# A change to a kernel

A Trainium2 kernel in raw Bass. Each change is traced through the code before it is run; then its result is given, and at the end why.

## The inputs

From the reference program:

~~~python
D_MODEL = 1024
BATCH = 1
SEQ = 256
DEPTH = 1
CTX_LEN = 256
GRID_W = 64
POOL_WINDOWS = (2, 4, 8, 16)
POOL_GROUPS = len(POOL_WINDOWS)
POOL_GROUP_DIM = 128
POOL_WIDTH = POOL_GROUPS * POOL_GROUP_DIM
GLA_HEADS = 4
GLA_DK = D_MODEL // 2
GLA_DV = D_MODEL
GLA_HK = GLA_DK // GLA_HEADS
GLA_HV = GLA_DV // GLA_HEADS
GLA_GATE_RANK = 16
GLA_GATE_NORMALIZER = 16.0
GLA_CHUNK = 64
N_BRANCHES = 2
IN_WIDTHS = (POOL_WIDTH, GLA_DK, GLA_DK, GLA_DV, GLA_DV, N_BRANCHES * D_MODEL, 2 * GLA_GATE_RANK)
IN_SPLITS = tuple(int(s) for s in np.cumsum(IN_WIDTHS)[:-1])
D_IN = int(sum(IN_WIDTHS))
N_GROUPS = 4
EXPERTS_PER_GROUP = 8
N_EXPERTS = N_GROUPS * EXPERTS_PER_GROUP
TOP_K_IN_GROUP = 2
D_EXPERT = D_MODEL // 2
MOD_CHUNKS = 6
EPS = 1e-6
DEPTH_2 = 2
CHUNK = 64
RMS_EPS = 1e-6
DN_WIDTH = D_MODEL // 2
DN_DHEAD = 128
DN_HEADS = DN_WIDTH // DN_DHEAD
DN_CONV = 4
SA_WIDTH = D_MODEL // 4
SA_DHEAD = 64
SA_HEADS = SA_WIDTH // SA_DHEAD
SA_DKV = SA_DHEAD
IDX_HEADS = 4
def setup_inputs(seed=0):
    out = dict(first_inputs(seed))
    for name, value in second_inputs(seed + 1).items():
        if name != "x":
            out[name + "_2"] = value
    return out
def setup_inputs(seed=0):
    import zlib
    import numpy as np
    out = dict(_drawn_inputs(seed))
    spreads = {}
    factors = {'router_grp_b': 8.0,
     'router_exp_b': 4.342,
     'hg_lb_2': 8.0,
     'hg_norm_2': 10.397,
     'gla_onorm_g': 2.914,
     'dn_norm_2': 5.892,
     'g_ffn_post_2': 3.044}
    for name, (base, spread) in spreads.items():
        noise = np.random.default_rng([zlib.crc32(name.encode()), seed]).standard_normal(out[name].shape)
        drawn = base * np.exp(spread * noise) if base else spread * noise
        out[name] = jnp.asarray(drawn.astype(out[name].dtype))
    for name, factor in factors.items():
        out[name] = (out[name] * factor).astype(out[name].dtype)
    return out
~~~

## The kernel

This version passes the check below. Parts that the changes do not touch are left out, as marked.

~~~python
from contextlib import ExitStack
import numpy as np
import concourse.bass as bass
from concourse import mybir
ALU = mybir.AluOpType
ACT = mybir.ActivationFunctionType
F32 = mybir.dt.float32
I32 = mybir.dt.int32
AX = mybir.AxisListType
P = 128
D = 1024
T = 256
KT = D // P
TT = T // P
# ... lines 15 to 24 left out
GH = 4
GDK = 512
# ... lines 27 to 34 left out
DNH = 4
# ... lines 36 to 38 left out
SAD = 64
TOPK = 64
HG = 256
D_FF = 2816
FFT = D_FF // P
FFN_CONV = 3
LAYERS = 2
U0, Q0, K0, V0, G0, GT0, LR0 = 0, 512, 1024, 1536, 2560, 3584, 5632
AQ0, AK0, AV0, AZ0, AB0, BQ0, BK0, BV0, BQI0, BKI0, BWI0, CQ0, CI0 = (
# ... lines 48 to 60 stand in the diff
    r, c = i[:, None], i[None, :]
    same = (r // CH) == (c // CH)
    parts = {
# ... lines 64 to 91 left out
    offs, arrs, at = {}, [], 0
# ... lines 93 to 100 left out
ROWS_B = [("g_mix_pre_2", 8), ("g_mix_post_2", 8), ("g_ffn_pre_2", 8), ("g_ffn_post_2", 8), ("dn_conv_2", 48),
          ("dn_norm_2", 1), ("hg_norm_2", 1), ("hg_lb_2", 2)]
NA = sum(n for _, n in ROWS_A)
NB = sum(n for _, n in ROWS_B)
NC3 = FFN_CONV * 2 * FFT
NC_HEAD = P - NB
LCOLS = NB + NC3
def row_at(rows, name):
    at = 0
    for n, k in rows:
        if n == name:
            return at
        at += k
    raise KeyError(name)
def build(nc, W, out):
    offs, _ = constants()
    ctx = ExitStack()
    with ctx:
# ... lines 119 to 126 left out
        def C(name):
            a, n = offs[name]
            return cst[:, a:a + n]
        ring = sb("ring", [P, 6, SLAB])
        colsA = sb("colsA", [P, NA])
        colsL = sb("colsL", [P, 2, LCOLS])
        logs = sb("logs", [P, 2, 8])
# ... lines 134 to 139 left out
        xT = sb("xT", [P, KT, T])
# ... lines 141 to 154 left out
        PS = ctx.enter_context(nc.psum_tensor("PS", [P, 8, 512], F32))
# ... lines 156 to 170 left out
        out_done = sem("out_done")
        psum_full = sem("psum_full")
        psum_free = [sem(f"psum_free{b}") for b in range(8)]
        idle = sem("idle")
        stages = [psum_full, *psum_free, idle, *ll]
        def S(name):
            if name not in sems:
                stages.append(sem(name))
            return sems[name]
        class Phase:
            def __init__(self, base=0):
                self.units, self.base, self.n, self.layer = [], base, 8 - base, 0
            def bank(self, pe, key):
                u = len(self.units)
                b = self.base + u % self.n
                self.units.append((self.layer, key))
                if u >= self.n:
                    pe.wait_ge(psum_free[b], u // self.n)
                return b
            def read(self, eng, key):
# ... lines 191 to 200 stand in the diff
            def __init__(self, eng, name):
# ... lines 202 to 210 left out
        out_T = out.rearrange("a t d -> (a t) d")
# ... lines 212 to 287 left out
        hT = A3.take(KT, T)
        cat = A3.take(KT, T)
        sc3 = A3.take(KT, T)
        cs = A3.take(12, T)
        sz = A3.take(DNH, T)
        eG = A3.take(DNH, T)
        DT = A3.take(DNH, TT, P)
# ... lines 295 to 314 left out
        cf = X3.take(2, T)
# ... lines 316 to 336 left out
        TK = Area(tok, 120)
        ab = TK.take(TT, 8)
        beta, gt, zt, Gc, eGc, eRc, bG = (TK.take(TT, 4) for _ in range(7))
# ... lines 340 to 343 left out
        gated = A3.view[:, 4096:4096 + FFT * T].rearrange("p (f t) -> p f t", f=FFT)
        gcv = A3.view[:, 10240:10240 + 2048].rearrange("p (b j t) -> p b j t", b=2, j=4)
        fT = A3.view[:, 12288:12288 + 2048].rearrange("p (k t) -> p k t", k=KT)
# ... lines 347 to 353 stand in the diff
        def ffn_tap(j, f):
            at = NB + j * 2 * FFT + f
            return colsL[:, ph3.layer, at:at + 1]
        PARAMS = []
        at = 0
# ... lines 359 to 363 left out
        for l in range(LAYERS):
            at = 0
# ... lines 366 to 421 left out
        where3 = {(n, j): i for i, (n, j, _) in enumerate(SL3)}
        loads3, total3 = [], [0, 0, 0]
        for i, (_, _, parts) in enumerate(SL3):
            total3[i % 3] += 16 * len(parts)
            loads3.append(total3[i % 3])
        last_unit3 = {}
# ... lines 428 to 432 left out
        def _(pe):
            mm = nc.tensor.matmul
            def tiles(ph, key, parts, K, start=0):
                b = ph.bank(pe, key)
                for place, lhsT, rhs in parts:
                    for k in range(K):
                        last = mm(PS[:, b, place] if not isinstance(place, tuple) else PS[place[0], b, place[1]],
                                  lhsT(k), rhs(k), start=(k == 0), stop=(k == K - 1))
                last.then_inc(psum_full, 1)
# ... lines 442 to 448 left out
            nc.tensor.transpose(PS[:, b, 0:16], rowsA[0:16, :], C("ident")[0:16, 0:16]).then_inc(psum_full, 1)
# ... lines 450 to 460 left out
            nc.tensor.transpose(PS[:, b, 0:NA], rowsA[:, :], C("ident")[0:NA, 0:NA]).then_inc(psum_full, 1)
# ... lines 462 to 474 left out
                    last = nc.tensor.transpose(PS[:, 0, f * P:(f + 1) * P], mrow[:, f * P:(f + 1) * P], C("ident"))
# ... lines 476 to 482 left out
            def when_ready(counts, view):
                seen = set()
                def rows(k):
                    if k not in seen:
                        seen.add(k)
                        for name, n in counts(k):
                            pe.wait_ge(S(name), n)
                    return view(k)
                return rows
# ... lines 492 to 506 left out
                nc.tensor.transpose(PS[:, b, l * LCOLS:l * LCOLS + P], rowsB[:, l, :], C("ident"))
# ... lines 508 to 694 left out
                    last = nc.tensor.transpose(PS[:, 4, f * P:(f + 1) * P], hidt[:, f * P:(f + 1) * P], C("ident"))
# ... lines 696 to 740 left out
            half = lambda i: slice(i * T, (i + 1) * T)
            def slab3(name, j=0, k=KT, n=512):
                i = where3[(name, j)]
                pe.wait_ge(ll[i % 3], total3[i % 3] * ph3.layer + loads3[i])
                return ring[:, i % 3, 0:k * n].rearrange("p (k n) -> p k n", k=k)
            def by_feature(w, key, c0, ntile, rhs, K=KT):
# ... lines 747 to 761 stand in the diff
                    last = nc.tensor.transpose(PS[:, b, i * P:(i + 1) * P], v, C("ident"))
                last.then_inc(psum_full, 1)
# ... lines 764 to 782 stand in the diff
                tiles(ph3, "wi", [(slice(t * 4, t * 4 + 4), *by_tok(w, BWI0 - BQI0, 4, t)) for t in range(TT)], KT)
                last_unit3[where3[("bi", 0)]] = "wi"
                for key in (("qi", 0), "ki"):
                    ph3.freed(pe, key)
                at = lambda t: slice(t * P, (t + 1) * P)
# ... lines 788 to 793 left out
                    pairs_by_rows("is", qi, kii, t)
# ... lines 795 to 801 stand in the diff
                w = slab3("cqf")
                by_feature(w, "cq", 0, 2, h)
                by_feature(w, "cf", 256, 2, h)
# ... lines 805 to 824 left out
                at = lambda t: slice(t * P, (t + 1) * P)
# ... lines 826 to 934 left out
                for g in range(2):
                    b = ph3.bank(pe, ("oa", g))
                    first = True
                    for i in range(2):
                        f = 2 * g + i
                        for t in range(TT):
                            mm(PS[:, b, i * T + t * P:i * T + (t + 1) * P], u[:, t, f, :], QK[:, f, t, :], start=first,
                               stop=False, skip_group_check=True)
                            first = False
# ... lines 944 to 971 left out
                pe.wait_ge(S("oa_ready"), due("oa_ready", 1))
                waited = []
                def mixers(k):
                    if k == 6 and not waited:
# ... lines 976 to 1014 stand in the diff
            sp.dma_start(cst[:, 0:early], W["consts"][:, 0:early]).then_inc(consts_in, 16)
            for s, name in enumerate(("ctx", "x")):
                sp.dma_start(xraw[:, s, :, :], W[name][0].rearrange("(t p) d -> p t d", p=P)).then_inc(x_in, 16)
# ... lines 1018 to 1049 left out
            first = {s: (src, k) for s, src, k in expert_weights(0)}
# ... lines 1051 to 1066 left out
            for l in range(LAYERS):
                ph3.layer = l
                for i, (name, j, parts) in enumerate(SL3):
                    if l or i >= 3:
# ... lines 1071 to 1074 left out
                        else:
                            sp.wait_ge(S("down_read"), due("down_read", SL3[before][1] + 1))
                        ph3.layer = l
                    for q, (wn, r0, r1, c0, c1, o) in enumerate(parts):
                        k, n = (r1 - r0) // P, c1 - c0
# ... lines 1080 to 1088 stand in the diff
            link = Chain(act, "act_step")
# ... lines 1090 to 1250 left out
            v2 = lambda v: v.rearrange("p (j t) -> p j t", j=2)
            link = Chain(act, "act_step")
            for l in range(LAYERS):
                ph3.layer = l
                def rs3(view, n, key, width=T):
                    b = ph3.read(act, key)
                    return rsqrt_mean(view, n, PS[:, b, 0:width], b, lambda e: ph3.freed(e, key))
                def rs3_all(view, parts):
                    for i, (n, key) in enumerate(parts):
                        b = ph3.read(act, key)
                        A(view[:, i * 512:(i + 1) * 512], PS[:, b, :], ACT.Ln, scale=1.0 / n, bias=C("eps"))\
                            .then_inc(psum_free[b], 1)
                    for n, key in parts:
                        ph3.freed(act, key)
                    return A(view, view, ACT.Exp, scale=-0.5)
# ... lines 1266 to 1281 stand in the diff
                b = ph3.read(act, "bv")
                A(vtk, PS[:, b, 0:TT * SAD].rearrange("p (t n) -> p t n", t=TT), ACT.Copy).then_inc(psum_free[b], 1)
# ... lines 1284 to 1289 left out
                for t in range(TT):
                    for par in range(2):
                        if t:
                            act.wait_ge(S("relu_used"), due("relu_used", par + 1))
# ... lines 1294 to 1317 stand in the diff
                b = ph3.read(act, "ci")
                A(cit, PS[:, b, :].rearrange("p (t n) -> p t n", t=TT), ACT.Copy).then_inc(psum_free[b], 1)
# ... lines 1320 to 1348 left out
                A(sc3[:, 0:4, :], cat[:, 0:4, :], ACT.Square).then_inc(S("oa_squares"), 1)
                rs3_all(fT[:, 0:4, :].rearrange("p k t -> p (k t)"), [(P, ("oam", g)) for g in range(2)])\
                    .then_inc(S("oam_ready"), 1)
                evac("oc", cat[:, 6:8, :])
# ... lines 1353 to 1379 stand in the diff
# ... lines 1380 to 1390 left out
            V.tensor_tensor(sqb[:, :, T:2 * T], xT[:, :, :], xT[:, :, :], ALU.mult).then_inc(S("squares"), 1)
# ... lines 1392 to 1688 left out
            v2 = lambda v: v.rearrange("p (j t) -> p j t", j=2)
# ... lines 1690 to 1709 stand in the diff
                per_head = lambda v: v.rearrange("p t h -> p h t").unsqueeze(3).broadcast_to([P, DNH, TT, P])
                V.tensor_copy(gx, per_head(gt)).then_inc(S("gx_ready"), 1)
                V.tensor_copy(bx, per_head(beta)).then_inc(S("gx_ready"), 1)
# ... lines 1713 to 1762 left out
                conv_tiles(1, "ak")
# ... lines 1764 to 1774 stand in the diff
                link(V.tensor_copy(Gc, G4[:, 0]))
                V.tensor_tensor(eRc, G4[:, 1], Gc, ALU.subtract).then_inc(psum_free[b], 1)
                ph3.freed(dve, "G")
                dve.sem_inc(S("Gc_ready"), 1)
                for g in range(2):
                    b = ph3.read(dve, ("Gb", g))
                    for i in range(2):
                        for t in range(TT):
                            o = (2 * i + t) * P
# ... lines 1784 to 1792 stand in the diff
                for g in range(2):
# ... lines 1794 to 1808 left out
                dve.sem_inc(S("MT_ready"), 1)
# ... lines 1810 to 1827 left out
                    V.tensor_tensor(kd[:, t], p3, h3(eRc[:, t]), ALU.mult).then_inc(S("kvb_ready"), 1)
                    V.tensor_tensor(kb[:, t], p3, h3(bG[:, t]), ALU.mult).then_inc(psum_free[b], 1)
                    ph3.freed(dve, ("kt", t))
                    dve.sem_inc(S("kvb_ready"), 1)
# ... lines 1832 to 1836 left out
                    dve.sem_inc(S("kvb_ready"), 1)
# ... lines 1838 to 1853 left out
                for lv in range(1, 6):
# ... lines 1855 to 1860 left out
                    for g in range(2):
                        if lv < 5:
                            ph3.freed(dve, ("XZ", lv, g))
# ... lines 1864 to 1870 stand in the diff
                link(ins)
# ... lines 1872 to 1882 left out
                V.tensor_scalar(args[:, 0:2, 0, :], args[:, 0:2, 0, :], 0.0, None, ALU.min).then_inc(S("hg_args"), 1)
# ... lines 1884 to 1939 left out
                ins.then_inc(S("Sh_ready"), 1)
                dve.wait_ge(S("oam_ready"), due("oam_ready", 1))
                link(V.scalar_tensor_tensor(cat[:, 0:4, :], cat[:, 0:4, :], cl("dn_norm_2"), fT[:, 0:4, :], ALU.mult, ALU.mult))
                V.tensor_tensor(cat[:, 0:4, :], cat[:, 0:4, :], sz, ALU.mult).then_inc(S("oa_ready"), 1)
# ... lines 1944 to 1965 stand in the diff
                        .then_inc(S("gated"), 1)
                for j in range(FFT // 2):
                    if j >= 2:
                        dve.wait_ge(S("gated"), due("gated", j - 1))
                    for v in range(2):
                        b = ph3.read(dve, ("up", j, v))
                        conv([gcv[:, j % 2, 2 * v + i, :] for i in range(2)], [PS[:, b, i * T:(i + 1) * T] for i in range(2)],
                             [[ffn_tap(q_, FFT * v + 2 * j + i) for q_ in range(FFN_CONV)] for i in range(2)])[-1]\
                            .then_inc(psum_free[b], 1)
                        ph3.freed(dve, ("up", j, v))
# ... lines 1976 to 1986 stand in the diff
# ... lines 1987 to 2026 left out
                nc.gpsimd.tensor_tensor(eR, eR, kc, ALU.mult).then_inc(S("kdec_ready"), 1)
# ... lines 2028 to 2051 left out
~~~

## The check

Each version is built for the chip and then run in the instruction-level simulator with its race detector on. The run must end, and the outputs must be finite and agree with the reference within bounds. A version can fail by a data race, a semaphore race, a deadlock, NaN or inf, wrong values, a read of memory that it has not written, or a refusal by the build. The simulator fills memory that was never written with NaN and refuses most reads of bytes that still belong to an earlier tile.

## Change 1, to the kernel above

~~~diff
--- before.py
+++ after.py
@@ -48,13 +48,16 @@
     0, 512, 1024, 1536, 2048, 2056, 2312, 2376, 2440, 2696, 2760, 2764, 3276)
 SLAB = 4096
 PER_LAYER = {
-    "AT_ready": 2, "B_ready": 12, "DT_arg": 2, "DT_exp": 1, "Gc_ready": 1, "MT_ready": 1, "Sh_ready": 1, "X0T_ready": 2,
-    "alog_exp": 1, "beta_ready": 1, "conv_ready": 2, "down_read": 5, "eGc_ready": 2, "fg_ready": 1, "g_ready": 1,
-    "gated": 11, "gelu_ready": 11, "gx_ready": 2, "h_ready3": 16, "hg_args": 1, "hg_exp": 3, "kdec_ready": 1,
-    "kvb_ready": 6, "l2_ready": 1, "lf_ready": 1, "oa_ready": 1, "oa_squares": 1, "oam_ready": 2, "oc_ready": 1,
+    "decay_exps": 4,
+    "qkv_steps": 3,
+    "dt_steps": 3,
+    "AT_ready": 2, "B_ready": 12, "DT_arg": 2, "Gc_ready": 1, "MT_ready": 1, "Sh_ready": 1, "X0T_ready": 2,
+    "conv_ready": 2, "down_read": 4, "down_first": 4, "first_copied": 4, "fg_ready": 1, "g_ready": 1,
+    "gated": 11, "gelu_ready": 11, "gx_ready": 2, "h_ready3": 32, "hg_args": 1, "hg_exp": 3, "kdec_ready": 1,
+    "kvb_ready": 6, "oa_ready": 1, "oa_squares": 1, "oam_ready": 2, "oc_ready": 1,
     "oc_squares": 1, "p_arg": 2, "p_exp": 2, "p_ready": 2, "qdec2_ready": 1, "qdec_ready": 1, "qk_levels": 2,
-    "qk_normed": 2, "qk_squares": 1, "relu_used": 4, "rs_ready": 4, "softplus": 1, "sq_f": 8, "sq_x2": 4, "v_silu": 1,
-    "x_new": 4, "zt_ready": 1,
+    "qk_normed": 2, "relu_used": 4, "rs_ready": 8, "sq_f": 12, "sq_x2": 8, "summed": 4,
+    "x_new": 8, "zt_ready": 1,
 }
 def constants():
     i = np.arange(P)
@@ -191,10 +194,14 @@
                 u = self.units.index((self.layer, key))
                 eng.wait_ge(psum_full, u + 1)
                 return self.base + u % self.n
+            def place(self, key):
+                return self.base + self.units.index((self.layer, key)) % self.n
             def freed(self, eng, key):
                 u = self.units.index((self.layer, key))
                 eng.wait_ge(psum_free[self.base + u % self.n], u // self.n + 1)
         ph1, ph2, ph3 = Phase(1), Phase(4), Phase()
+        def th(t):
+            return slice(t * P, (t + 1) * P)
         def due(name, n=1):
             return PER_LAYER[name] * ph3.layer + n
         class Chain:
@@ -347,7 +354,7 @@
         fsq = A3.view[:, 14336:14336 + 2048].rearrange("p (k t) -> p k t", k=KT)
         rs = A3.view[:, 16384:16384 + 256]
         rsb = A3.view[:, 14336:14336 + 2048]
-        outt = fT.rearrange("p k t -> p (k t)").rearrange("p (t d) -> p t d", t=TT)
+        outt = sc3.rearrange("p k t -> p (k t)").rearrange("p (t d) -> p t d", t=TT)
         def cl(name, j=0, n=1):
             a = row_at(ROWS_B, name) + j
             return colsL[:, ph3.layer, a:a + n]
@@ -747,15 +754,15 @@
                 for g in range(0, ntile, 2):
                     tiles(ph3, (key, g // 2), [(half(i), lambda k, f=g + i: w[:, k, c0 + f * P:c0 + (f + 1) * P], rhs)
                                                for i in range(2)], K)
-            def square_sums(key, src, waits):
-                b = ph3.bank(pe, key)
+            def half_sums(b, n, src, t, ready):
                 for k in range(KT):
-                    if k in waits:
-                        waits[k]()
-                    last = mm(PS[:, b, half(0)], C("ones"), src[:, k, :], start=(k == 0), stop=(k == KT - 1))
-                last.then_inc(psum_full, 1)
-            def stage(name, n=1):
-                return lambda: pe.wait_ge(S(name), due(name, n))
+                    for name, count in ready(k):
+                        pe.wait_ge(S(name), count)
+                    last = mm(PS[:, b, n * P:(n + 1) * P], C("ones"), src[:, k, th(t)], start=(k == 0), stop=(k == KT - 1))
+                last.then_inc(S("summed") if n else psum_full, 1)
+            def when_new(name, first, per=4):
+                counts = [due(name, first + k // per) for k in range(KT)]
+                return lambda k: ((name, counts[k]),) if k % per == 0 else ()
             def turn(key, parts):
                 b = ph3.bank(pe, key)
                 for i, v in enumerate(parts):
@@ -764,19 +771,57 @@
             for l in range(LAYERS):
                 ph3.layer = l
                 h = lambda k: hT[:, k, :]
-                square_sums("ms0", sc3, {0: stage("sq_x2", -1), 4: stage("sq_x2", 0)} if l else {})
+                if l == 0:
+                    b = ph3.bank(pe, "ms0")
+                    for k in range(KT):
+                        last = mm(PS[:, b, half(0)], C("ones"), sc3[:, k, :], start=(k == 0), stop=(k == KT - 1))
+                    last.then_inc(psum_full, 1)
                 w = slab3("b", n=BQI0 - AB0)
                 def by_tok(w, c0, n, t):
                     return (lambda k: hT[:, k, t * P:(t + 1) * P], lambda k: w[:, k, c0:c0 + n])
-                first = when_ready(lambda k: (("h_ready3", due("h_ready3", k + 1)),), h)
-                tiles(ph3, "ab", [(slice(t * 8, t * 8 + 8), lambda k, t=t: first(k)[:, t * P:(t + 1) * P],
-                                   lambda k: w[:, k, 0:8]) for t in range(TT)], KT)
-                by_feature(w, "bq", BQ0 - AB0, 2, h)
-                twice = lambda w, c0: [((slice(i * 64, i * 64 + 64), half(0)), lambda k: w[:, k, c0:c0 + 64], h)
-                                       for i in range(2)]
-                tiles(ph3, "bk", twice(w, BK0 - AB0), KT)
-                tiles(ph3, "bv", [(slice(t * SAD, (t + 1) * SAD), *by_tok(w, BV0 - AB0, SAD, t)) for t in range(TT)], KT)
-                last_unit3[where3[("b", 0)]] = "bv"
+                def twice(w, c0):
+                    return [((slice(i * 64, i * 64 + 64), half(0)), lambda k: w[:, k, c0:c0 + 64], h) for i in range(2)]
+                ready = [when_ready(lambda k, t=t: (("h_ready3", due("h_ready3", KT * t + k + 1)),),
+                                    lambda k, t=t: hT[:, k, th(t)]) for t in range(TT)]
+                def token_part(b, c0, n, o, t, last_part):
+                    for k in range(KT):
+                        last = mm(PS[:, b, o + t * n:o + (t + 1) * n], ready[t](k), w[:, k, c0:c0 + n], start=(k == 0),
+                                  stop=(k == KT - 1))
+                    if last_part:
+                        last.then_inc(psum_full, 1)
+                def bq_part(b, t):
+                    for i in range(2):
+                        c0 = BQ0 - AB0 + i * P
+                        for k in range(KT):
+                            last = mm(PS[:, b, i * T + t * P:i * T + (t + 1) * P], w[:, k, c0:c0 + P], ready[t](k),
+                                      start=(k == 0), stop=(k == KT - 1))
+                    if t:
+                        last.then_inc(psum_full, 1)
+                def bk_part(b, t):
+                    for i in range(2):
+                        c0 = BK0 - AB0
+                        for k in range(KT):
+                            last = mm(PS[i * 64:i * 64 + 64, b, th(t)], w[:, k, c0:c0 + 64], ready[t](k),
+                                      start=(k == 0), stop=(k == KT - 1))
+                    if t:
+                        last.then_inc(psum_full, 1)
+                b_ab = ph3.bank(pe, "ab")
+                token_part(b_ab, 0, 8, 0, 0, False)
+                if l:
+                    tail_sums[0]()
+                b_bq = ph3.bank(pe, ("bq", 0))
+                bq_part(b_bq, 0)
+                b_bv = ph3.bank(pe, "bv")
+                token_part(b_bv, BV0 - AB0, SAD, 0, 0, False)
+                if l:
+                    tail_sums[1]()
+                b_bk = ph3.bank(pe, "bk")
+                bk_part(b_bk, 0)
+                token_part(b_ab, 0, 8, 0, 1, True)
+                bq_part(b_bq, 1)
+                token_part(b_bv, BV0 - AB0, SAD, 0, 1, True)
+                bk_part(b_bk, 1)
+                last_unit3[where3[("b", 0)]] = "bk"
                 w = slab3("bi", n=CQ0 - BQI0)
                 by_feature(w, "qi", 0, 2, h)
                 tiles(ph3, "ki", twice(w, BKI0 - BQI0), KT)
@@ -795,7 +840,7 @@
                 for name in ("aq", "ak", "av"):
                     by_feature(slab3(name), name, 0, 4, h)
                     last_unit3[where3[(name, 0)]] = (name, 1)
-                pe.wait_ge(S("qk_squares"), due("qk_squares", 1))
+                pe.wait_ge(S("qkv_steps"), due("qkv_steps", 1))
                 for g in range(4):
                     tiles(ph3, ("l2", g), [(half(i), lambda k: C("ones"), lambda k, f=2 * g + i: sc3[:, f, :])
                                            for i in range(2)], 1)
@@ -976,39 +1021,103 @@
                         pe.wait_ge(S("oc_ready"), due("oc_ready", 1))
                         waited.append(k)
                     return cat[:, k, :]
+                def out_unit(t, j, between=None):
+                    w = slab3("out", j)
+                    b = ph3.bank(pe, ("out", t, j))
+                    for i in range(4):
+                        if i == 2 and between:
+                            between()
+                        for k in range(KT):
+                            last = mm(PS[:, b, th(i)], w[:, k, th(i)], mixers(k)[:, th(t)], start=(k == 0),
+                                      stop=(k == KT - 1))
+                    last.then_inc(psum_full, 1)
+                out_unit(0, 0)
+                out_unit(0, 1)
+                bs = ph3.bank(pe, ("middle_sums", 0))
+                out_unit(1, 0, lambda: half_sums(bs, 0, fsq, 0, when_new("sq_f", 1)))
+                out_unit(1, 1, lambda: half_sums(bs, 1, sc3, 0, when_new("sq_x2", 1)))
+                bs1 = ph3.bank(pe, ("middle_sums", 1))
                 for j in range(2):
-                    by_feature(slab3("out", j), ("out", j), 0, 4, mixers)
-                    last_unit3[where3[("out", j)]] = (("out", j), 1)
-                square_sums("ms1", fsq, {2 * g: stage("sq_f", g + 1) for g in range(4)})
-                square_sums("ms2", sc3, {0: stage("sq_x2"), 4: stage("sq_x2", 2)})
-                second = when_ready(lambda k: (("h_ready3", due("h_ready3", KT + k + 1)),), h)
+                    last_unit3[where3[("out", j)]] = ("out", 1, j)
+                second = [when_ready(lambda k, t=t: (("h_ready3", due("h_ready3", (2 + t) * KT + k + 1)),),
+                                     lambda k, t=t: hT[:, k, th(t)]) for t in range(TT)]
+                def up_slab(j):
+                    slab3("up", j)
+                    return ring[:, where3[("up", j)] % 3, :].rearrange("p (v k n) -> p v k n", v=2, k=KT)
+                def up_part(b, j, v, t):
+                    w2 = up_slab(j)
+                    for i in range(2):
+                        for k in range(KT):
+                            last = mm(PS[:, b, i * T + t * P:i * T + (t + 1) * P], w2[:, v, k, th(i)], second[t](k),
+                                      start=(k == 0), stop=(k == KT - 1))
+                    if t:
+                        last.then_inc(psum_full, 1)
+                early = []
+                for j in range(2):
+                    for v in range(2):
+                        early.append((ph3.bank(pe, ("up", j, v)), j, v))
+                        up_part(*early[-1], 0)
+                        if (j, v) == (0, 0):
+                            half_sums(bs1, 0, fsq, 1, when_new("sq_f", 3))
+                        elif (j, v) == (1, 0):
+                            half_sums(bs1, 1, sc3, 1, when_new("sq_x2", 3))
+                for b, j, v in early:
+                    up_part(b, j, v, 1)
+                for j in range(2, FFT // 2):
+                    w2 = up_slab(j)
+                    for v in range(2):
+                        tiles(ph3, ("up", j, v), [(half(i), lambda k, i=i: w2[:, v, k, i * P:(i + 1) * P], h)
+                                                  for i in range(2)], KT)
                 for j in range(FFT // 2):
-                    w = slab3("up", j)
-                    w2 = ring[:, where3[("up", j)] % 3, :].rearrange("p (v k n) -> p v k n", v=2, k=KT)
-                    for v in range(2):
-                        tiles(ph3, ("up", j, v), [(half(i), lambda k, i=i: w2[:, v, k, i * P:(i + 1) * P], second)
-                                                  for i in range(2)], KT)
                     last_unit3[where3[("up", j)]] = ("up", j, 1)
-                banks = [ph3.bank(pe, ("down", g)) for g in range(4)]
-                for j in range(0, FFT, 4):
-                    kk_ = min(4, FFT - j)
-                    w = slab3("down", j // 4, kk_, D)
-                    pe.wait_ge(S("gated"), due("gated", min(j + 4, FFT) // 2))
+                bt = ph3.bank(pe, ("end_sums", 0))
+                banks = [ph3.bank(pe, ("down", g)) for g in range(3)]
+                if l + 1 == LAYERS:
+                    b_out = [ph3.bank(pe, ("xo", 0, g)) for g in range(2)]
+                banks.append(ph3.bank(pe, ("down", 3)))
+                for j in range(0, 16, 4):
+                    w = slab3("down", j // 4, 4, D)
+                    pe.wait_ge(S("gated"), due("gated", (j + 4) // 2))
                     for f in range(KT):
-                        for k in range(kk_):
+                        for k in range(4):
                             last = mm(PS[:, banks[f // 2], half(f % 2)], w[:, k, f * P:(f + 1) * P], gated[:, j + k, :],
-                                      start=(f % 2 == 0 and j + k == 0), stop=(f % 2 == 1 and j + k == FFT - 1),
-                                      skip_group_check=True)
-                            if j + k == FFT - 1 and f % 2 == 1:
-                                last.then_inc(psum_full, 1)
-                    if j + 4 < FFT:
-                        last.then_inc(S("down_read"), 1)
-                last_unit3[where3[("down", (FFT - 1) // 4)]] = ("down", 3)
-                square_sums("ms3", fsq, {2 * g: stage("sq_f", g + 5) for g in range(4)})
-            for t in range(TT):
-                for g in range(2):
-                    pe.wait_ge(S("x_new"), due("x_new", 3 + g))
-                    turn(("xo", t, g), [xT[:, 4 * g + k, t * P:(t + 1) * P] for k in range(4)])
+                                      start=(f % 2 == 0 and j + k == 0), stop=False, skip_group_check=True)
+                    last.then_inc(S("down_read"), 1)
+                rest = [(slab3("down", k // 4, min(4, FFT - 4 * (k // 4)), D), k) for k in range(16, FFT)]
+                pe.wait_ge(S("gated"), due("gated", FFT // 2))
+                def down_part(f, t):
+                    for w, k in rest:
+                        last = mm(PS[:, banks[f // 2], (f % 2) * T + t * P:(f % 2) * T + (t + 1) * P],
+                                  w[:, k % 4, th(f)], gated[:, k, th(t)], start=False, stop=(k == FFT - 1),
+                                  skip_group_check=True)
+                    if f % 2:
+                        last.then_inc(psum_full if t else S("down_first"), 1)
+                def out_turned(t, g, b):
+                    pe.wait_ge(S("x_new"), due("x_new", 5 + 2 * t + g))
+                    for k in range(4):
+                        last = nc.tensor.transpose(PS[:, b, th(k)], xT[:, 4 * g + k, th(t)], C("ident"))
+                    last.then_inc(psum_full, 1)
+                for f in range(KT):
+                    down_part(f, 0)
+                bt1 = ph3.bank(pe, ("end_sums", 1))
+                for f in range(KT):
+                    if f % 2 == 0:
+                        pe.wait_ge(S("first_copied"), due("first_copied", f // 2 + 1))
+                    down_part(f, 1)
+                    if f == 0:
+                        half_sums(bt, 0, fsq, 0, when_new("sq_f", 5, 2))
+                    if f == 5 and l + 1 < LAYERS:
+                        half_sums(bt, 1, sc3, 0, when_new("sq_x2", 5))
+                    if f == 6 and l + 1 == LAYERS:
+                        for g in range(2):
+                            out_turned(0, g, b_out[g])
+                for j in (4, 5):
+                    last_unit3[where3[("down", j)]] = ("down", 3)
+                tail_sums = [lambda b=bt1, r=when_new("sq_f", 9, 2): half_sums(b, 0, fsq, 1, r),
+                             lambda b=bt1, r=when_new("sq_x2", 7): half_sums(b, 1, sc3, 1, r)]
+            tail_sums[0]()
+            for g in range(2):
+                out_turned(1, g, ph3.bank(pe, ("xo", 1, g)))
         @block.sync
         def _(sp):
             early = offs["one"][0] + 1
@@ -1080,9 +1189,10 @@
                         base = q * k * n if len(parts) > 1 else 0
                         sp.dma_start(ring[:, i % 3, base:base + k * n].rearrange("p (k n) -> p k n", k=k),
                                      lw(wn, l, r0, r1, c0, c1)).then_inc(ll[i % 3], 16)
-            sp.wait_ge(S("out_copied"), 4)
-            sp.dma_start(out_T.rearrange("(t p) d -> p t d", p=P), outt).then_inc(out_done, 16)
-            sp.wait_ge(out_done, 16)
+            for t in range(TT):
+                sp.wait_ge(S("out_copied"), 2 * t + 2)
+                sp.dma_start(out_T[t * P:(t + 1) * P, :], outt[:, t, :]).then_inc(out_done, 16)
+            sp.wait_ge(out_done, 32)
         @block.scalar
         def _(act):
             A = nc.scalar.activation
@@ -1266,16 +1376,20 @@
                 def evac(key, dst, fn=ACT.Copy, **kw):
                     b = ph3.read(act, key)
                     A(dst, v2(PS[:, b, :]), fn, **kw).then_inc(psum_free[b], 1)
-                rs3(rs, D, "ms0").then_inc(S("rs_ready"), 1)
+                if l == 0:
+                    b = ph3.read(act, "ms0")
+                    link(A(rs, PS[:, b, 0:T], ACT.Ln, scale=1.0 / D, bias=C("eps")))
+                    A(rs, rs, ACT.Exp, scale=-0.5).then_inc(S("rs0_ready"), 1)
+                    act.sem_inc(psum_free[b], 1)
                 b = ph3.read(act, "ab")
                 A(ab, PS[:, b, 0:16].rearrange("p (t n) -> p t n", t=TT), ACT.Copy).then_inc(psum_free[b], 1)
                 ph3.freed(act, "ab")
-                A(beta, ab[:, :, 0:4], ACT.Sigmoid).then_inc(S("beta_ready"), 1)
+                A(beta, ab[:, :, 0:4], ACT.Sigmoid).then_inc(S("dt_steps"), 1)
                 log_exp_table()
                 act.wait_ge(S("zt_ready"), due("zt_ready", 1))
-                A(logs[:, l, 0:4], logs[:, l, 0:4], ACT.Exp).then_inc(S("alog_exp"), 1)
+                A(logs[:, l, 0:4], logs[:, l, 0:4], ACT.Exp).then_inc(S("dt_steps"), 1)
                 link(A(eRc, eRc, ACT.Exp))
-                A(eRc, eRc, ACT.Ln, bias=C("one")).then_inc(S("softplus"), 1)
+                A(eRc, eRc, ACT.Ln, bias=C("one")).then_inc(S("dt_steps"), 1)
                 evac(("bq", 0), qb)
                 b = ph3.read(act, "bk")
                 A(kbb, PS[:, b, 0:T], ACT.Copy).then_inc(psum_free[b], 1)
@@ -1294,24 +1408,24 @@
                         evac(("is", t, par), relu[:, par], ACT.Relu)
                 act.wait_ge(S("conv_ready"), due("conv_ready", 1))
                 link(A(cs[:, 0:8, :], cs[:, 0:8, :], ACT.Silu))
-                A(sc3[:, :, :], cs[:, 0:8, :], ACT.Square).then_inc(S("qk_squares"), 1)
+                A(sc3[:, :, :], cs[:, 0:8, :], ACT.Square).then_inc(S("qkv_steps"), 1)
                 act.wait_ge(S("conv_ready"), due("conv_ready", 2))
-                A(cs[:, 8:12, :], cs[:, 8:12, :], ACT.Silu).then_inc(S("v_silu"), 1)
+                A(cs[:, 8:12, :], cs[:, 8:12, :], ACT.Silu).then_inc(S("qkv_steps"), 1)
                 log_exp_table()
-                rs3_all(rsb, [(1.0, ("l2", g)) for g in range(4)]).then_inc(S("l2_ready"), 1)
+                rs3_all(rsb, [(1.0, ("l2", g)) for g in range(4)]).then_inc(S("qkv_steps"), 1)
                 evac(("cq", 0), cq, ACT.Silu)
                 evac(("cf", 0), cf, ACT.Sigmoid)
                 log_exp_table()
                 act.wait_ge(S("Gc_ready"), due("Gc_ready", 1))
-                A(eGc, Gc, ACT.Exp).then_inc(S("eGc_ready"), 1)
-                A(eRc, eRc, ACT.Exp).then_inc(S("eGc_ready"), 1)
+                A(eGc, Gc, ACT.Exp).then_inc(S("decay_exps"), 1)
+                A(eRc, eRc, ACT.Exp).then_inc(S("decay_exps"), 1)
                 act.wait_ge(S("DT_arg"), due("DT_arg", 2))
-                A(DT, DT, ACT.Exp).then_inc(S("DT_exp"), 1)
+                A(DT, DT, ACT.Exp).then_inc(S("decay_exps"), 1)
                 for g in range(2):
                     b = ph3.read(act, ("Gb", g))
                     A(eG[:, 2 * g:2 * g + 2, :], v2(PS[:, b, :]), ACT.Exp).then_inc(psum_free[b], 1)
                 act.wait_ge(S("fg_ready"), due("fg_ready", 1))
-                A(cf, cf, ACT.Ln).then_inc(S("lf_ready"), 1)
+                A(cf, cf, ACT.Ln).then_inc(S("decay_exps"), 1)
                 for t in range(TT):
                     act.wait_ge(S("p_arg"), due("p_arg", t + 1))
                     A(pr[:, t], pr[:, t], ACT.Exp, scale=SAD ** -0.5).then_inc(S("p_exp"), 1)
@@ -1353,27 +1467,69 @@
                 ph3.freed(act, "oc")
                 A(sc3[:, 6:8, :], cat[:, 6:8, :], ACT.Square).then_inc(S("oc_squares"), 1)
                 rs3(fT[:, 4:6, :].rearrange("p k t -> p (k t)"), 64, "ocm", 512).then_inc(S("oam_ready"), 1)
-                def squares(key):
-                    for g in range(4):
-                        b = ph3.read(act, key(g))
-                        A(fsq[:, 2 * g:2 * g + 2, :], v2(PS[:, b, :]), ACT.Square).then_inc(S("sq_f"), 1)
-                squares(lambda g: (("out", g // 2), g % 2))
-                rs3(rs, D, "ms1").then_inc(S("rs_ready"), 1)
-                def squares_of_x(n):
+                def squares_of(key, t, parts):
+                    b = ph3.read(act, key)
+                    A(fsq[:, parts, th(t)], PS[:, b, :].rearrange("p (k c) -> p k c", c=P), ACT.Square)\
+                        .then_inc(S("sq_f"), 1)
+                def squares_of_down(g, t):
+                    if t:
+                        b = ph3.read(act, ("down", g))
+                        src = v2(PS[:, b, :])[:, :, th(t)]
+                    else:
+                        act.wait_ge(S("first_copied"), due("first_copied", g + 1))
+                        src = fT[:, 2 * g:2 * g + 2, th(0)]
+                    A(fsq[:, 2 * g:2 * g + 2, th(t)], src, ACT.Square).then_inc(S("sq_f"), 1)
+                def squares_of_x(n, t):
                     for i in range(2):
-                        act.wait_ge(S("x_new"), due("x_new", n + i + 1))
-                        A(sc3[:, 4 * i:4 * i + 4, :], xT[:, 4 * i:4 * i + 4, :], ACT.Square).then_inc(S("sq_x2"), 1)
-                squares_of_x(0)
-                rs3(rs, D, "ms2").then_inc(S("rs_ready"), 1)
+                        act.wait_ge(S("x_new"), due("x_new", n + i))
+                        A(sc3[:, 4 * i:4 * i + 4, th(t)], xT[:, 4 * i:4 * i + 4, th(t)], ACT.Square)\
+                            .then_inc(S("sq_x2"), 1)
+                def half_root(key, n, t, summed=0):
+                    if n == 0:
+                        b = ph3.read(act, (key, t))
+                    else:
+                        act.wait_ge(S("summed"), due("summed", summed))
+                        b = ph3.place((key, t))
+                    ins = A(rs[:, th(t)], PS[:, b, th(n)], ACT.Ln, scale=1.0 / D, bias=C("eps"))
+                    if n:
+                        ins.then_inc(psum_free[b], 1)
+                        ph3.freed(act, (key, t))
+                    else:
+                        link(ins)
+                    A(rs[:, th(t)], rs[:, th(t)], ACT.Exp, scale=-0.5).then_inc(S("rs_ready"), 1)
+                for j in range(2):
+                    squares_of(("out", 0, j), 0, slice(4 * j, 4 * j + 4))
+                half_root("middle_sums", 0, 0)
+                squares_of_x(1, 0)
+                squares_of(("out", 1, 0), 1, slice(0, 4))
+                half_root("middle_sums", 1, 0, 1)
+                squares_of(("out", 1, 1), 1, slice(4, 8))
+                half_root("middle_sums", 0, 1)
+                squares_of_x(3, 1)
+                half_root("middle_sums", 1, 1, 2)
                 nc.scalar.preload_act_table_set("gelu_apprx_tanh_and_others")
                 for j in range(FFT // 2):
                     ph3.freed(act, ("up", j, 0))
                     A(gcv[:, j % 2, 0:2, :], gcv[:, j % 2, 0:2, :], ACT.Gelu_apprx_tanh).then_inc(S("gelu_ready"), 1)
                 log_exp_table()
-                squares(lambda g: ("down", g))
-                rs3(rs, D, "ms3").then_inc(S("rs_ready"), 1)
+                for g in range(4):
+                    squares_of_down(g, 0)
+                half_root("end_sums", 0, 0)
                 if l + 1 < LAYERS:
-                    squares_of_x(2)
+                    squares_of_x(5, 0)
+                    half_root("end_sums", 1, 0, 3)
+                else:
+                    b = ph3.read(act, ("xo", 0, 1))
+                    A(outt[:, 0, 512:1024], PS[:, b, :], ACT.Copy).then_inc(S("out_copied"), 1)
+                for g in range(4):
+                    squares_of_down(g, 1)
+                half_root("end_sums", 0, 1)
+                if l + 1 < LAYERS:
+                    squares_of_x(7, 1)
+                    half_root("end_sums", 1, 1, 4)
+                else:
+                    b = ph3.read(act, ("xo", 1, 1))
+                    A(outt[:, 1, 512:1024], PS[:, b, :], ACT.Copy).then_inc(S("out_copied"), 1)
         @block.vector
         def _(dve):
             V = nc.vector
@@ -1690,20 +1846,23 @@
             link = Chain(dve, "vec_step")
             for l in range(LAYERS):
                 ph3.layer = l
-                def norm(n, name):
-                    dve.wait_ge(S("rs_ready"), due("rs_ready", n))
+                def norm(name, t, at):
+                    a = row_at(ROWS_B, name)
                     for k in range(KT):
-                        V.scalar_tensor_tensor(hT[:, k, :], xT[:, k, :], cl(name, k), rs, ALU.mult, ALU.mult)\
-                            .then_inc(S("h_ready3"), 1)
-                norm(1, "g_mix_pre_2")
-                dve.wait_ge(S("beta_ready"), due("beta_ready", 1))
+                        V.scalar_tensor_tensor(hT[:, k, th(t)], xT[:, k, th(t)], colsL[:, at, a + k:a + k + 1], rs[:, th(t)],
+                                               ALU.mult, ALU.mult).then_inc(S("h_ready3"), 1)
+                if l == 0:
+                    dve.wait_ge(S("rs0_ready"), 1)
+                    for t in range(TT):
+                        norm("g_mix_pre_2", t, 0)
+                dve.wait_ge(S("dt_steps"), due("dt_steps", 1))
                 bc = lambda v: v.unsqueeze(1).broadcast_to([P, TT, 4])
                 link(V.tensor_tensor(zt, ab[:, :, 4:8], bc(logs[:, l, 4:8]), ALU.add))
                 V.scalar_tensor_tensor(eRc, zt, -1.0, zt, ALU.mult, ALU.min).then_inc(S("zt_ready"), 1)
                 link(V.tensor_scalar(zt, zt, 0.0, None, ALU.max))
-                dve.wait_ge(S("softplus"), due("softplus", 1))
+                dve.wait_ge(S("dt_steps"), due("dt_steps", 3))
                 link(V.tensor_tensor(zt, zt, eRc, ALU.add))
-                dve.wait_ge(S("alog_exp"), due("alog_exp", 1))
+                dve.wait_ge(S("dt_steps"), due("dt_steps", 2))
                 link(V.tensor_tensor(zt, zt, bc(logs[:, l, 0:4]), ALU.mult))
                 V.tensor_scalar(gt, zt, -1.0, None, ALU.mult).then_inc(S("g_ready"), 1)
                 dve.wait_ge(S("g_ready"), due("g_ready", 1))
@@ -1764,11 +1923,11 @@
                 dve.sem_inc(S("conv_ready"), 1)
                 conv_tiles(2, "av")
                 dve.sem_inc(S("conv_ready"), 1)
-                dve.wait_ge(S("l2_ready"), due("l2_ready", 1))
+                dve.wait_ge(S("qkv_steps"), due("qkv_steps", 3))
                 rq = rsb.rearrange("p (h t) -> p h t", h=8)
                 V.scalar_tensor_tensor(cs[:, 0:4, :], cs[:, 0:4, :], float(P ** -0.5), rq[:, 0:4, :], ALU.mult, ALU.mult)\
                     .then_inc(S("qk_normed"), 1)
-                dve.wait_ge(S("v_silu"), due("v_silu", 1))
+                dve.wait_ge(S("qkv_steps"), due("qkv_steps", 2))
                 V.tensor_tensor(cs[:, 4:8, :], cs[:, 4:8, :], rq[:, 4:8, :], ALU.mult).then_inc(S("qk_normed"), 1)
                 b = ph3.read(dve, "G")
                 G4 = PS[:, b, 0:16].rearrange("p (i t h) -> p i t h", i=2, t=TT)
@@ -1784,9 +1943,9 @@
                             ins = V.tensor_scalar(DT[:, 2 * g + i, t, :], PS[:, b, o:o + P], Gc[:, t, 2 * g + i:2 * g + i + 1],
                                                   0.0, ALU.subtract, ALU.min)
                     ins.then_inc(S("DT_arg"), 1)
-                dve.wait_ge(S("eGc_ready"), due("eGc_ready", 2))
+                dve.wait_ge(S("decay_exps"), due("decay_exps", 2))
                 link(V.tensor_tensor(bG, beta, eGc, ALU.mult))
-                dve.wait_ge(S("DT_exp"), due("DT_exp", 1))
+                dve.wait_ge(S("decay_exps"), due("decay_exps", 3))
                 f4 = lambda v: v.rearrange("p h t c -> p (h t) c")
                 link(V.tensor_tensor(f4(DT), f4(DT), C("incl").unsqueeze(1).broadcast_to([P, 8, P]), ALU.mult))
                 z4 = lambda v, g: v[:, 2 * g:2 * g + 2].rearrange("p h t c -> p (h t c)")
@@ -1864,7 +2023,7 @@
                         ph3.freed(dve, ("ZX", lv, g))
                     if lv == 1:
                         soften(1)
-                dve.wait_ge(S("lf_ready"), due("lf_ready", 1))
+                dve.wait_ge(S("decay_exps"), due("decay_exps", 4))
                 ph3.freed(dve, "ob")
                 for i in range(2):
                     ins = V.tensor_tensor_scan(Bc[:, i, :], C("reset")[:, T:2 * T], cf[:, i, :], 0.0, ALU.mult, ALU.add)
@@ -1944,22 +2103,24 @@
                 dve.wait_ge(S("oam_ready"), due("oam_ready", 2))
                 link(V.scalar_tensor_tensor(cat[:, 6:8, :], cat[:, 6:8, :], cl("hg_norm_2"), fT[:, 4:6, :], ALU.mult, ALU.mult))
                 V.tensor_tensor(cat[:, 6:8, :], cat[:, 6:8, :], cg, ALU.mult).then_inc(S("oc_ready"), 1)
-                def add_normed(n, name, key):
+                def add_normed(n, name, t, src, frees):
                     dve.wait_ge(S("rs_ready"), due("rs_ready", n))
                     for i in range(2):
                         for k in range(4 * i, 4 * i + 4):
-                            b = ph3.read(dve, key(k // 2))
-                            ins = V.scalar_tensor_tensor(fT[:, k, :], PS[:, b, (k % 2) * T:(k % 2 + 1) * T], cl(name, k), rs,
-                                                         ALU.mult, ALU.mult)
-                            if k % 2:
-                                ins.then_inc(psum_free[b], 1)
-                        ph3.freed(dve, key(2 * i))
-                        ph3.freed(dve, key(2 * i + 1))
-                        V.tensor_tensor(xT[:, 4 * i:4 * i + 4, :], xT[:, 4 * i:4 * i + 4, :], fT[:, 4 * i:4 * i + 4, :], ALU.add)\
-                            .then_inc(S("x_new"), 1)
-                add_normed(2, "g_mix_post_2", lambda g: (("out", g // 2), g % 2))
-                dve.wait_ge(S("x_new"), due("x_new", 2))
-                norm(3, "g_ffn_pre_2")
+                            ins = V.scalar_tensor_tensor(fT[:, k, th(t)], src(k), cl(name, k), rs[:, th(t)], ALU.mult, ALU.mult)
+                            if frees(k):
+                                ins.then_inc(psum_free[ph3.place(frees(k))], 1)
+                                ph3.freed(dve, frees(k))
+                        if not frees(4 * i + 3):
+                            link(ins)
+                        V.tensor_tensor(xT[:, 4 * i:4 * i + 4, th(t)], xT[:, 4 * i:4 * i + 4, th(t)],
+                                        fT[:, 4 * i:4 * i + 4, th(t)], ALU.add).then_inc(S("x_new"), 1)
+                for t in range(TT):
+                    add_normed(2 * t + 1, "g_mix_post_2", t, lambda k: PS[:, ph3.place(("out", t, k // 4)), th(k % 4)],
+                               lambda k: ("out", t, k // 4) if k % 4 == 3 else None)
+                    dve.wait_ge(S("x_new"), due("x_new", 2 * t + 2))
+                    dve.wait_ge(S("rs_ready"), due("rs_ready", 2 * t + 2))
+                    norm("g_ffn_pre_2", t, l)
                 def gate(j):
                     dve.wait_ge(S("gelu_ready"), due("gelu_ready", j + 1))
                     V.tensor_tensor(gated[:, 2 * j:2 * j + 2, :], gcv[:, j % 2, 0:2, :], gcv[:, j % 2, 2:4, :], ALU.mult)\
@@ -1976,11 +2137,26 @@
                     if j:
                         gate(j - 1)
                 gate(FFT // 2 - 1)
-                add_normed(4, "g_ffn_post_2", lambda g: ("down", g))
-            for t in range(TT):
-                for g in range(2):
-                    b = ph3.read(dve, ("xo", t, g))
-                    V.tensor_copy(outt[:, t, g * 512:(g + 1) * 512], PS[:, b, :]).then_inc(S("out_copied"), 1)
+                per = 2 if l + 1 < LAYERS else 1
+                for g in range(4):
+                    dve.wait_ge(S("down_first"), due("down_first", g + 1))
+                    V.tensor_copy(fT[:, 2 * g:2 * g + 2, th(0)], v2(PS[:, ph3.place(("down", g)), :])[:, :, th(0)])\
+                        .then_inc(S("first_copied"), 1)
+                def down_second(k):
+                    at = (k % 2) * T + P
+                    return PS[:, ph3.place(("down", k // 2)), at:at + P]
+                for t in range(TT):
+                    if t == 0:
+                        dve.wait_ge(S("first_copied"), due("first_copied", 4))
+                    add_normed(5 + per * t, "g_ffn_post_2", t, down_second if t else lambda k: fT[:, k, th(0)],
+                               lambda k: ("down", k // 2) if t and k % 2 else None)
+                    if l + 1 < LAYERS:
+                        dve.wait_ge(S("x_new"), due("x_new", 2 * t + 6))
+                        dve.wait_ge(S("rs_ready"), due("rs_ready", 2 * t + 6))
+                        norm("g_mix_pre_2", t, l + 1)
+                    else:
+                        b = ph3.read(dve, ("xo", t, 0))
+                        V.tensor_copy(outt[:, t, 0:512], PS[:, b, :]).then_inc(S("out_copied"), 1)
         @block.gpsimd
         def _(pool):
             def reset_stages(engines):
~~~

### Trace

1. The diff in order.
- PER_LAYER: merged names `dt_steps`, `qkv_steps` and `decay_exps`. New `down_first`, `first_copied` and `summed`. New counts include h_ready3 32, rs_ready 8, x_new 8, sq_x2 8 and sq_f 12.
- Phase: adds `place`, which waits for nothing. `th(t)` is a 128-column half.
- `outt` moves from fT to sc3.
- PE head: `half_sums` writes column block n of one bank. ab, bq, bv and bk are split by token half, with the previous layer's tail sums in between.
- PE middle: `out` units by (t, j), `middle_sums`, and early up parts.
- PE end: `end_sums`, down split by half, `xo` units.
- SP: two output DMAs.
- ACT: `half_root`, squares by half, two `out_copied` copies.
- DVE: `norm` and `add_normed` by half, the first down halves copied into fT.

2. Merged counters. ACT increments `dt_steps` at beta (1), alog (2) and softplus (3). DVE waits 1, 3, 2. The second increment stands behind `zt_ready`, which DVE gives after its wait for 1. `qkv_steps` is Square 1, v Silu 2, l2 3. PE waits 1, DVE waits 3 and then 2. `decay_exps` is eGc 1, eRc 2, DT 3, lf 4, and DVE waits 2, 3, 4. One engine makes all increments of each, and ScalarE is strict FIFO by the Trainium skill's TensorE page. The values agree.

3. `psum_full` requires completions in allocation order. Layer 0 head: ms0, ab, bq, bv, bk are allocated, and they complete in that order. Middle: allocation is out00, out01, middle 0, out10, out11, middle 1, up00, up01, up10, up11. Middle 0's n=0 increment comes inside out10. Middle 1's comes after `up_part(0,0,0)`, and up units increment only at t=1. The order holds.

4. Same question at the end, last layer. Allocation: end0, down0, down1, down2, xo00, xo01, down3, end1. Increments: `half_sums(bt, 0, ...)` after f=0, down0 at f=1, down1 at f=3, down2 at f=5, both xo after f=6, down3 at f=7, end1 in `tail_sums[0]()`. They match. In layer 0 end1 completes in the next layer's head, before ab's second half. They match there too.

5. Counts. x_new is 1,2 / 3,4 in the middle and 5,6 / 7,8 at the end. `squares_of_x` uses n = 1, 3, 5, 7 plus i, and `out_turned` waits 5+2t+g. rs_ready: the middle gives 1 to 4 and DVE waits 1, 2, 3, 4. The layer 0 end gives 5 to 8 and DVE waits 5, 6, 7, 8. The last layer gives 5 and 6, and `per = 1` waits 5 and 6. h_ready3: 16 at the start of layer 0, 17 to 32 for the ffn, then 33 to 40 for layer 1 t=0, where PE waits 32+k+1. sq_f is 1 to 4 in the middle, 5 to 8 and 9 to 12 at the end. All agree.

6. Can PE write block 1 of a sums bank while ACT reads block 0? `half_sums(bs, 1, ...)` waits `sq_x2` 1. ACT gives that after `link(ins)` on the Ln of block 0. That is ordered. Start flags there clear only bits over a finished group, and block 0's data stays, as the Trainium skill's PSUM page says.

7. Down banks. DVE copies columns `th(0)` after `down_first` g+1. PE writes the `rest` parts of the second half only after `pe.wait_ge(S("first_copied"), due("first_copied", f // 2 + 1))`. ACT's t=0 squares read fT, not PSUM. ACT's t=1 reads come before rs_ready 6 (7 in layer 0), and DVE reads the bank after that. No two engines meet in these banks.

8. Overlays. sc3 is A3 columns 4096 to 6143 and gated starts at 4096, so sc3 shares gated tiles 0 to 7. End squares and `outt` write it only after x_new 5 or later, hence after the first down loop. The `rest` parts read tiles 16 to 21, from 8192 up. `gate(0)` follows gelu 1, which is queued behind `half_root("middle_sums", 1, 1, 2)`, so sc3 has been summed by then. No clash is visible.

9. Bank reuse, layer 0 to 1. Let end0 be u: down0..3 are u+1..u+4, end1 u+5, ab u+6, bq u+7, bv u+8, bk u+9. bv needs end0 freed, and `half_root("end_sums", 1, 0, 3)` does that: `if n: ins.then_inc(psum_free[b], 1)`. bk needs down0, freed by the t=1 `add_normed` from rs_ready 7. That needs `tail_sums[0]`, already issued. No cycle.

10. Bank reuse, last layer. Let end0 be u again: down0 u+1, down1 u+2, down2 u+3, xo00 u+4, xo01 u+5, down3 u+6, end1 u+7. Then `out_turned(1, g, ph3.bank(pe, ("xo", 1, g)))` makes xo10 u+8 and xo11 u+9. `ph3 = Phase()` has base 0 and n 8, so xo10 takes end0's bank. The wait is `pe.wait_ge(psum_free[b], u // self.n)` with u+8, one more than end0's own allocation required: every tenant of that bank must have freed it, end0 included.

11. Who frees end0 there? ACT runs `half_root("end_sums", 0, 0)` with n=0, whose branch is `link(ins)` and has no psum_free. The n=1 call stands under `if l + 1 < LAYERS`, false for l=1. The other branch reads xo01 and increments only `out_copied`. DVE's `frees` name down and out units only. So the bank's count stays one short.

12. Could an extra increment make up for it? ms0 gives one `act.sem_inc(psum_free[b], 1)`. ab, bq, out, down and each middle_sums give one. up gives one per unit. Layer 0's end sums give one each. No printed unit gives two. Left-out units are unchanged, and their counts met exact waits. The deficit stands.

13. Consequence. PE stops at xo10 after `tail_sums[0]`. DVE waits in `ph3.read(dve, ("xo", 1, 0))` and ACT in the read of ("xo", 1, 1). `out_copied` stays at 2. SP waits for 4. Nobody can raise psum_free.

14. Ring slabs: the `rest` parts hold down 4 and 5 together in two of three slots. The deciding release lines are partly left out, and nothing printed shows a fault.

15. Weighing: no printed access before this point is unordered, and the counts of the first layer close. The missing release of end0 in the last layer is met on every schedule, so the forecast is a hang at the allocation of the second half's output transposes.

Verdict before the run: it deadlocks (chance of passing: 5 in 100).

### Result

The version deadlocked.

~~~text
DeadlockException: Deadlock detected!
simulate(): machine quiescent with 7 timeline(s) still parked — deadlock:
  The program has branches, so an instruction said to be still to come may never run.
  Core 0: PE is stuck at I-5171 (EventSemaphore, just before kernel.py:1098): psum_free7 (Sem138) is 33 and must be >= 34. Everything found on this core that adds to it has run; DVE I-8177 (TensorScalarPtr, kernel.py:1880) is the last in program order.
  Core 0: SP is stuck at I-5448 (DMACopy, kernel.py:1194): out_copied (Sem205) is 2 and must be >= 4. ACT I-6201 (Activation, kernel.py:1532) would add 1, but ACT is stuck at it; 1 more instruction would add to it.
  Core 0: PL is stuck at I-8438 (EventSemaphore, just after kernel.py:2204): barrier_Pool_Activation_PE_DVE_SP_gather (Sem96) is 0 and must be >= 4. SP I-8435 (Drain, just after kernel.py:1194) would add 1, but comes 2 instructions after I-5448, where SP is stuck; 3 more instructions would add to it.
  Core 0: DVE is stuck at I-8302 (TensorCopy, kernel.py:2159): psum_full (Sem130) is 279 and must be >= 280. PE I-5175 (Matmult, kernel.py:1098) would add 1, but comes 4 instructions after I-5171, where PE is stuck; 1 more instruction would add to it.
  Core 0: ACT is stuck at I-6201 (Activation, kernel.py:1532): psum_full (Sem130) is 279 and must be >= 281. PE I-5175 (Matmult, kernel.py:1098) would add 1, but comes 4 instructions after I-5171, where PE is stuck; 1 more instruction would add to it.
~~~

## Trying a fix

Steps 10 and 11 found this: PE's `psum_free7 (Sem138) is 33 and must be >= 34` is ("xo", 1, 0), unit 279, in the bank of ("end_sums", 0), unit 271, which the last layer never frees. ACT, its only reader there, must free it; `link` already waits for its Ln.

~~~diff
--- before.py
+++ after.py
@@ -1520,4 +1520,5 @@
                     half_root("end_sums", 1, 0, 3)
                 else:
+                    act.sem_inc(psum_free[ph3.place(("end_sums", 0))], 1)
                     b = ph3.read(act, ("xo", 0, 1))
                     A(outt[:, 0, 512:1024], PS[:, b, :], ACT.Copy).then_inc(S("out_copied"), 1)
~~~

The increment brings psum_free7 to 34 once the Ln has been waited for, in the form that ms0 uses. It runs only in the last layer, so layer 0 gets no surplus. ("xo", 1, 1) needs the bank of down 0, which the t=1 `add_normed` frees. The later increments of `out_copied` follow both counted ones through rs_ready 6 and DVE order. The remaining risk is a fault in the final copies or values, which the hang hid. Chance of passing: 88 in 100.

The patched version passed the check.

The run confirms that the missing increment caused the hang: with it, the version ends and its values pass in the simulator (it was not run on a chip). The patch cures the fault and gives up nothing of the change. That `link` waits for the Ln rests on the left-out body of `Chain`. The last layer's `("end_sums", 1)` is still never released; no later unit takes its bank, but a further unit could.

## Why change 1 failed

The rule comes from the code: a unit may take a bank only once the bank's count holds one release for each earlier tenant, in every layer. Before the change each sums unit was read once, through `rs3`, under no printed condition that a layer could fail; the release itself stands in the left-out body of `rsqrt_mean`. The change put two sums in one unit and left the release to the second, which the last layer skips. A chip would hang too, since the Trainium skill's page on debugging hangs names unsatisfiable semaphore waits as a cause (not run).

The trace in hindsight. The forecast was right. Steps 10 and 11 decided it, and the message confirms both. It also confirms step 13: `out_copied` 2 of 4, with DVE and ACT in the reads of the two second-half `xo` units. Step 12 rested partly on left-out lines for earlier releases, and the 33 settles that doubt for bank 7. Step 14 rested on left-out release lines; the patched version met no fault there in the simulator.

To carry over. When the release of a bank stands in a step that some layer skips, as where one allocation serves two sums and only the second frees it, check that layer: with eight banks, count eight units on and see whether a later allocation waits for that release.
